# A change to a kernel

A Trainium2 kernel in Tile. Each change is traced through the code before it is run; then its result is given, and at the end why.

## The inputs

From the reference program:

~~~python
D_MODEL = 1024
BATCH = 1
SEQ = 1024
DEPTH = 1
GRID_W = 64
CTX_LEN = 256
LRU_WIDTH = 1280
LRU_BLOCKS = 16
LRU_BLOCK = LRU_WIDTH // LRU_BLOCKS
LRU_CONV = 4
LRU_C = 8.0
RWKV_HEAD = 64
RWKV_WIDTH = 1024
RWKV_HEADS = RWKV_WIDTH // RWKV_HEAD
LORA_W = 64
LORA_A = 64
LORA_G = 160
RWKV_IN = 3 * RWKV_WIDTH + 2 * LORA_W + 2 * LORA_A + LORA_G
N_IN = 2 * LRU_WIDTH + RWKV_IN + 2 * D_MODEL
D_FF = ((8 * D_MODEL // 3 + 255) // 256) * 256
RMS_EPS = 1e-6
GN_EPS = 64e-5
L2_EPS = 1e-12
kernel_name = 'hybrid_rglru_rwkv7_prefix_block'
~~~

The reference program's inputs, by name, type and shape:

~~~text
x: float32 [1, 1024, 1024]
c: float32 [1, 1024]
ctx: float32 [1, 256, 1024]
c_ctx: float32 [1024]
norm_mix_g: float32 [1, 1024]
norm_ffn_g: float32 [1, 1024]
w_mod: float32 [1, 1024, 6144]
b_mod: float32 [1, 6144]
w_in: float32 [1, 1024, 8096]
lru_conv_w: float32 [1, 2, 4, 1280]
lru_conv_b: float32 [1, 2, 1280]
lru_wa: float32 [1, 2, 16, 80, 80]
lru_ba: float32 [1, 2, 1280]
lru_wx: float32 [1, 2, 16, 80, 80]
lru_bx: float32 [1, 2, 1280]
lru_lambda: float32 [1, 2, 1280]
w_o_lru: float32 [1, 1280, 1024]
rwkv_mu: float32 [1, 2, 3488]
rwkv_w0: float32 [1, 2, 1024]
rwkv_w2: float32 [1, 2, 64, 1024]
rwkv_a0: float32 [1, 2, 1024]
rwkv_a2: float32 [1, 2, 64, 1024]
rwkv_g2: float32 [1, 160, 1024]
rwkv_k_k: float32 [1, 1024]
rwkv_k_a: float32 [1, 1024]
rwkv_r_k: float32 [1, 16, 64]
rwkv_ln_g: float32 [1, 1024]
rwkv_ln_b: float32 [1, 1024]
w_o_rwkv: float32 [1, 1024, 1024]
w_out: float32 [1, 1024, 1024]
w_ffn_in: float32 [1, 1024, 5632]
w_ffn_out: float32 [1, 2816, 1024]
norm_final_g: float32 [1024]
~~~

## The kernel

This version passes the check below. Parts that the changes do not touch are left out, as marked.

~~~python
import math
from contextlib import ExitStack
import concourse.bass as bass
import concourse.tile as tile
from concourse import mybir
from concourse._compat import with_exitstack
F32 = mybir.dt.float32
F32R = mybir.dt.float32r
AF = mybir.ActivationFunctionType
ALU = mybir.AluOpType
AX = mybir.AxisListType
PSUM = bass.MemoryType.PSUM
DRAM = bass.MemoryType.DRAM
P = 128
D = 1024
KD = D // P
SEQ = 1024
CTX = 256
T = SEQ + CTX
GRID_W = 64
ROWS = SEQ // GRID_W
LRU = 1280
LBLK = 16
LB = 80
NH = 16
NU = 2 * NH
NSTEP = T // 32
DFF = 2816
KF = DFF // P
# ... lines 30 to 32 left out
RMS_EPS = 1e-6
GN_EPS = 64e-5
L2_EPS = 1e-12
SEGS = ((0, 512), (512, 512), (1024, 256))
UX0, UY0, R0, K0, V0, WD0, AD0, GD0, GL0, GR0 = 0, 10, 20, 28, 36, 44, 45, 46, 47, 55
NOSYNC = mybir.DependencyInfo(mybir.DependencyClass.NoSync, mybir.DependencyReason.DATA)
class Ctx:
    act_last = None
    def act(self, *a, **b):
        ins = self.nc.scalar.activation(*a, **b).ins
        if self.act_last is not None:
            self.tc.add_manual_dep(ins, self.act_last, NOSYNC, reason="table order")
        self.act_last = ins.name
def bcast(ap, axis, n):
    a = ap.unsqueeze(axis)
    shape = list(a.shape)
    shape[axis] = n
    return a.to_broadcast(shape)
def split(nc, hi, lo, src, eng=None):
    nc.scalar.copy(hi, src)
    (eng or nc.vector).tensor_tensor(lo, src, hi.bitcast(F32), ALU.subtract)
def load_split(k, src, n, tag, eng=None):
    nc = k.nc
    raw = k.wpool.tile([P, n], F32, name="wraw_" + tag, tag="wraw", bufs=k.wbufs[0])
    nc.sync.dma_start(raw, src)
    hi = k.wpool.tile([P, n], F32R, name="whi_" + tag, tag="whi", bufs=k.wbufs[1])
    lo = k.wpool.tile([P, n], F32R, name="wlo_" + tag, tag="wlo", bufs=k.wbufs[1])
    split(nc, hi, lo, raw, eng)
    return hi, lo
def mm3(nc, out, wh, wl, xh, xl, first, last):
    nc.tensor.matmul(out, wh, xh, start=first, stop=False)
    nc.tensor.matmul(out, wh, xl, start=False, stop=False)
    nc.tensor.matmul(out, wl, xh, start=False, stop=last)
def rstd_all(k, pool, psum, src, n, tag, bufs=2):
    nc = k.nc
    sq = pool.tile([P, KD, n], F32, name="sq_" + tag, tag="sq", bufs=bufs)
    nc.scalar.activation(sq, src, AF.Square)
    ss = psum.tile([P, 512], F32, name="ss_" + tag, tag="ss", bufs=k.ssbufs)
    for kk in range(KD):
        nc.tensor.matmul(ss[:, 0:n], k.ones, sq[:, kk], start=(kk == 0), stop=(kk == KD - 1))
    rt = pool.tile([P, n], F32, name="rt_" + tag, tag="rt", bufs=2)
    nc.scalar.activation(rt, ss[:, 0:n], AF.Sqrt, bias=k.eps_rms, scale=1.0 / D)
    rs = pool.tile([P, n], F32, name="rs_" + tag, tag="rstd", bufs=5)
    nc.vector.reciprocal(rs, rt)
    return rs
def modulated(k, pool, src, rs, n, gs, sh, hi, lo, tag):
    nc = k.nc
    for kk in range(KD):
        t = pool(kk) if callable(pool) else pool.tile([P, n], F32, name=f"mt_{tag}_{kk}", tag="mt", bufs=4)
        nc.vector.scalar_tensor_tensor(t, src[:, kk], gs[:, kk:kk + 1], rs, ALU.mult, ALU.mult)
        nc.scalar.activation(hi[:, kk], t, AF.Identity, bias=sh[:, kk:kk + 1])
        nc.vector.scalar_tensor_tensor(lo[:, kk], t, sh[:, kk:kk + 1], hi[:, kk].bitcast(F32), ALU.add, ALU.subtract)
def adaln_pe(k, pool, psum, t, cs):
    nc = k.nc
    wm = pool.tile([P, 2, D], F32, name=f"wm{t}", tag="wm", bufs=2)
    nc.sync.dma_start(wm, k.A["w_mod"][t:t + 2].rearrange("t p f -> p t f"))
    ps = psum.tile([P, 2, 2], F32, name=f"psmod{t}", tag="psmod", bufs=2)
    for i in range(2):
        for kk in range(KD):
            nc.tensor.matmul(ps[:, i], wm[:, i, kk * P:(kk + 1) * P], k.csil[:, kk], start=(kk == 0), stop=(kk == KD - 1))
    nc.vector.tensor_tensor(k.modv[:, t:t + 2], ps, bcast(k.bmod[:, t:t + 2], 2, 2), ALU.add)
def adaln_dve(k, pool, csb, t, cs, n=2):
    nc = k.nc
    wm = pool.tile([P, n, D], F32, name=f"wmt{t}", tag="wmt", bufs=2 if n > 1 else 1)
    nc.sync.dma_start(wm, k.A["w_modT"][t - 8:t - 8 + n].rearrange("t p f -> p t f"))
    for i in range(n):
        for c in cs:
            scr = wm[:, i]
            if c < len(cs) - 1:
                scr = pool.tile([P, D], F32, name=f"scr{t}_{i}_{c}", tag="scr", bufs=1)
            nc.vector.scalar_tensor_tensor(scr, wm[:, i], 1.0, csb[:, c], ALU.mult, ALU.mult, accum_out=k.modv[:, t + i, c:c + 1])
    for c in cs:
        nc.vector.tensor_tensor(k.modv[:, t:t + n, c], k.modv[:, t:t + n, c], k.bmod[:, t:t + n], ALU.add)
def silu_rows(k, pool, n):
    csb = pool.tile([P, n, D], F32, name="csb")
    k.nc.sync.dma_start(csb, bcast(k.A["c_rows"][0:n], 0, P))
    k.nc.scalar.activation(csb, csb, AF.Silu)
    return csb
def small(k, name, shape, pool=None):
    t = (pool or k.cpool).tile(shape, F32, name="c_" + name)
    k.nc.sync.dma_start(t, k.A[name])
    return t
def phase0(k):
# ... lines 116 to 122 left out
    k.ones = k.cpool.tile([P, P], F32, name="ones")
    nc.gpsimd.memset(k.ones, 1.0)
    k.eps_rms = k.cpool.tile([P, 1], F32, name="eps_rms")
    nc.gpsimd.memset(k.eps_rms, RMS_EPS)
    k.eps_gn = k.cpool.tile([P, 1], F32, name="eps_gn")
    nc.gpsimd.memset(k.eps_gn, GN_EPS)
    k.csil = k.cpool.tile([P, KD, 2], F32, name="csil")
    nc.scalar.activation(k.csil, cc, AF.Silu)
    k.modv = k.cpool.tile([P, 48, 2], F32, name="modv")
def phase0_h(k):
    nc, A = k.nc, k.A
    with k.tc.tile_pool(name="p0", bufs=1) as pool, k.tc.tile_pool(name="ps0", bufs=1, space=PSUM) as ps:
        csb = silu_rows(k, pool, 2)
        xs, rs = [], []
        for s in range(5):
            xt = pool.tile([P, KD, 256], F32, name=f"xt{s}")
# ... lines 139 to 145 left out
        gs = k.cpool.tile([P, 2, KD], F32, name="gs_mix")
        sh = k.cpool.tile([P, 2, KD], F32, name="sh_mix")
# ... lines 148 to 153 left out
def inproj(k, m, ps, has_ctx, mt=P, src=None):
    nc = k.nc
    src = k.A["w_in"][m] if src is None else src
    outs = [(ps.tile([P, 512], F32, name=f"pin{m}_{c}", tag="in", bufs=k.inbufs)[0:mt, 0:w], c, w) for c, w in SEGS[0:3 if has_ctx else 2]]
    for f in range(2):
        n = KD // 2 * mt
        raw = k.wpool.tile([P, n], F32, name=f"wraw{m}_{f}", tag="wraw", bufs=2)
        nc.sync.dma_start(raw, src[:, f * n:(f + 1) * n])
        hi = k.wpool.tile([P, n], F32R, name=f"whi{m}_{f}", tag="whi", bufs=2)
        lo = k.wpool.tile([P, n], F32R, name=f"wlo{m}_{f}", tag="wlo", bufs=2)
# ... lines 164 to 170 left out
def phase_ux(k):
    nc = k.nc
    k.inbufs = 3
    with k.tc.tile_pool(name="pux", bufs=1) as pool, k.tc.tile_pool(name="psux", bufs=2, space=PSUM) as ps, \
            k.tc.tile_pool(name="pl1", bufs=1) as k.lpool1, k.tc.tile_pool(name="plru", bufs=4) as lp:
# ... lines 176 to 179 left out
        for m in range(10):
            outs = inproj(k, UX0 + m, ps, True)
            u = pool.tile([P, T], F32, name=f"ux{m}", tag="ux")
            ul = u[:, 0:SEQ].rearrange("p (r c) -> p r c", c=GRID_W)
            for q in range(2):
                nc.scalar.copy(ul[:, :, 32 * q:32 * q + 32], outs[q][0].rearrange("p (c r) -> p r c", r=ROWS))
            nc.scalar.copy(u[:, SEQ:T], outs[2][0])
            nc.sync.dma_start(k.ux_d[m * P:(m + 1) * P, :], u)
            while done < 1 + 11 * (m * P // LB - 1):
# ... lines 189 to 191 left out
        for q in range(NFILL):
# ... lines 193 to 196 left out
            for j in range(KD * q // NFILL, KD * (q + 1) // NFILL):
                outs = inproj(k, V0 + j, ps, True)
                with k.tc.high_priority(offset=1500):
                    zv = shift(k, pool, outs, V0 + j - R0, P, "ux")
                v_rows(k, pool, ps, zv, j)
        for _ in bg:
            pass
NFILL = 12
def plain(k, pool, ps, start=0):
    jobs = [(UY0 + i, k.uy_d, i) for i in range(10)]
    jobs += [(GL0 + i, k.gl_d, i) for i in range(8)] + [(GR0 + i, k.gr_d, i) for i in range(8)]
    for m, dst, i in jobs[start:]:
        for o, c, w in inproj(k, m, ps, False):
            u = pool.tile([P, 512], F32, name=f"ev{m}_{c}", tag="ev", bufs=1)
            k.nc.scalar.copy(u, o)
            k.nc.sync.dma_start(dst[i * P:(i + 1) * P, c:c + w], u)
        yield
def prio_next(k, g, off):
    with k.tc.high_priority(offset=off):
        next(g, None)
def lru_consts(k):
# ... lines 218 to 224 left out
    w = [k.lpool1.tile(n, F32, name=f"lt{i}") for i in range(5)]
# ... lines 226 to 238 left out
    k.cpos = k.lpool1.tile(n, F32, name="cpos")
    nc.vector.scalar_tensor_tensor(k.cpos, p, 2.0, ab, ALU.mult, ALU.add)
    nc.vector.tensor_scalar(k.cpos, k.cpos, 8.0, None, ALU.mult)
    k.cneg = k.lpool1.tile(n, F32, name="cneg")
    nc.vector.tensor_scalar(k.cneg, k.cpos, -1.0, None, ALU.mult)
UPAD = 3 + CTX + 3 + SEQ + 3
UQ = CTX + 3 + SEQ
LGB = (3, 4, 4, 6)
def lru_blocks(k, pool, ps):
    nc = k.nc
    ups = [k.lpool1.tile([LB, UPAD], F32, name=f"upad{i}") for i in range(2)]
# ... lines 250 to 253 left out
    def load(n):
        up = ups[n % 2]
        rows = slice(n * LB, (n + 1) * LB)
        nc.sync.dma_start(up[:, 3:3 + CTX], k.ux_d[rows, SEQ:T])
        nc.sync.dma_start(up[:, 6 + CTX:6 + CTX + SEQ], k.ux_d[rows, 0:SEQ])
        gw = pool.tile([LB, 2, 2, LB], F32, name=f"gw{n}", tag="gw", bufs=2)
        nc.sync.dma_start(gw, k.A["lru_w"][n])
        return up, gw
    def conv(n):
        up, gw = load(n)
        out = []
        for d in range(2):
            xc = pool.tile([LB, UQ], F32, name=f"lxc{n}_{d}", tag="lxc", bufs=LGB[3])
            tap = lambda j: up[:, j:j + UQ] if d == 0 else up[:, 6 - j:6 - j + UQ]
            nc.scalar.activation(xc, tap(3), AF.Identity, bias=k.lcb[:, n, d:d + 1], scale=k.lcw[:, n, d, 3:4])
            for j in range(3):
                nc.vector.scalar_tensor_tensor(xc, tap(j), k.lcw[:, n, d, j:j + 1], xc, ALU.mult, ALU.add)
            out.append([xc, gw])
        return out
# ... lines 273 to 275 left out
    nxt = conv(0)
    yield
    for n in range(LBLK + 1):
        cur, nxt = nxt, None
        if n + 1 < LBLK:
            nxt = conv(n + 1)
            yield
        if n < LBLK:
            gw = cur[0][1]
            sc = lambda v, d: v[:, n, d:d + 1]
            st = lambda nm, d, b: pool.tile([LB, UQ], F32, name=f"{nm}{n}_{d}", tag=nm, bufs=b)
            cur = [[cur[d][0], st("lg0", d, LGB[0]), st("lg1", d, LGB[1]), st("la", d, LGB[2])] for d in range(2)]
            for d in range(2):
                for g in range(2):
                    t = cur[d][1 + g]
                    for o, w in ((0, 1024), (1024, UQ - 1024)):
                        pg = ps.tile([LB, 1024], F32, name=f"pg{n}_{d}_{g}_{o}", tag="pg", bufs=2)
                        for q in range(0, w, 512):
                            e = min(512, w - q)
                            nc.tensor.matmul(pg[:, q:q + e], gw[:, g, d], cur[d][0][:, o + q:o + q + e], start=True, stop=True)
                        act(t[:, o:o + w], pg[:, 0:w], AF.Sigmoid, bias=sc(k.lba if g == 0 else k.lbx, d))
                    yield
            for d in range(2):
                xc, r, gi, a = cur[d]
                act(a, r, AF.Exp, scale=sc(k.cneg, d))
                act(r, r, AF.Tanh, scale=sc(k.cpos, d))
                nc.gpsimd.tensor_tensor(gi, gi, xc, ALU.mult)
                nc.gpsimd.tensor_tensor(xc, a, a, ALU.mult)
                nc.vector.scalar_tensor_tensor(xc, xc, 1.0, r, ALU.add, ALU.mult)
                yield
        if prev is not None:
            for d in range(2):
                act(prev[d][0], prev[d][0], AF.Sqrt)
            yield
            for d in range(2):
                s, _, gi, a = prev[d]
                h = a
                nc.vector.tensor_tensor(s, s, gi, ALU.mult)
                c0, l0 = slice(0, CTX), slice(CTX + 3, UQ)
                if d == 0:
                    nc.vector.tensor_tensor_scan(h[:, c0], a[:, c0], s[:, c0], 0.0, ALU.mult, ALU.add)
                    nc.vector.tensor_tensor_scan(h[:, l0], a[:, l0], s[:, l0], h[:, CTX - 1:CTX], ALU.mult, ALU.add)
                else:
                    rv = lambda v, q: v[:, q][:, ::-1]
                    nc.vector.tensor_tensor_scan(rv(h, c0), rv(a, c0), rv(s, c0), 0.0, ALU.mult, ALU.add)
                    nc.vector.tensor_tensor_scan(rv(h, l0), rv(a, l0), rv(s, l0), h[:, 0:1], ALU.mult, ALU.add)
                yield
            ho = prev[0][0]
            v = lambda h: h[:, CTX + 3:UQ].rearrange("p (r c) -> p r c", c=GRID_W)
            nc.vector.tensor_tensor(ho[:, 0:SEQ].rearrange("p (c r) -> p r c", r=ROWS), v(prev[0][3]), v(prev[1][3]), ALU.add)
            nc.sync.dma_start(k.lru_d[(n - 1) * LB:n * LB, :], ho[:, 0:SEQ])
            yield
        prev = cur
def shift(k, pool, outs, m, mt, tag, bufs=1):
    nc = k.nc
    n = T if len(outs) == 3 else SEQ
    z = pool.tile([mt, n], F32, name=f"z{m}", tag=tag, bufs=bufs)
    mu = k.mu[:, m] if m < 27 else k.mu2
    cm = k.cmu[:, m:m + 1] if m < 27 else k.cmu2
    for p, o, w in outs:
        nc.scalar.activation(z[:, o:o + w], p, AF.Identity, scale=cm[0:mt])
    for p, o, w in outs:
        r = min(w, SEQ - 1) if o == 0 else w - 1
        l = 0 if o == 512 else 1
        for x, y, c in ((slice(o + 1, o + 1 + r), slice(0, r), 0), (slice(o + l - 1, o + w - 1), slice(l, w), 1)):
            nc.vector.scalar_tensor_tensor(z[:, x], p[:, y], mu[0:mt, c:c + 1], z[:, x], ALU.mult, ALU.add)
    return z
def mu_consts(k):
    nc = k.nc
    k.mu = small(k, "mu", [P, 27, 2], k.hpool)
    k.mu2 = small(k, "mu2", [LORA_G2, 2], k.hpool)
    for n, mu, sh in (("cmu", k.mu, [P, 27]), ("cmu2", k.mu2, [LORA_G2, 1])):
        c = k.hpool.tile(sh, F32, name=n)
        flat = mu if len(mu.shape) == 3 else bcast(mu, 1, 1)
        nc.vector.tensor_reduce(c, flat, AX.X, ALU.add)
        nc.vector.tensor_scalar(c, c, -1.0, 1.0, ALU.mult, ALU.add)
        setattr(k, n, c)
def a2_consts(k):
    nc = k.nc
    k.blk2 = small(k, "blk2", [P, 2], k.c2pool)
    k.rkblk = small(k, "rkblk", [P, KD, 2], k.c2pool)
    k.kk_k = small(k, "rwkv_k_k", [P, KD], k.c2pool)
    k.ka = small(k, "rwkv_k_a", [P, KD], k.c2pool)
    k.ka1 = k.c2pool.tile([P, KD], F32, name="ka1")
    nc.vector.tensor_scalar(k.ka1, k.ka, -1.0, 1.0, ALU.mult, ALU.add)
    k.w0 = small(k, "rwkv_w0", [P, 2, KD], k.c2pool)
    k.a0 = small(k, "rwkv_a0", [P, 2, KD], k.c2pool)
def kk_norm(k, pool, ps, zk, j):
    nc = k.nc
    ss = ps.tile([P, 10, 2], F32, name=f"kss{j}", tag="aux")
    for o, n in SEGS:
        sq = pool.tile([P, 512], F32, name=f"ksq{j}_{o}", tag="ksq", bufs=2)
        nc.scalar.activation(sq[:, 0:n], zk[:, o:o + n], AF.Square, scale=k.kk_k[:, j:j + 1])
        for t in range(n // P):
            nc.tensor.matmul(ss[:, o // P + t], sq[:, t * P:(t + 1) * P], k.blk2, start=True, stop=True)
    rt = pool.tile([P, 10, 2], F32, name=f"krt{j}", tag="krt", bufs=1)
    nc.scalar.activation(rt, ss, AF.Sqrt)
    nc.vector.tensor_scalar(rt, rt, L2_EPS, None, ALU.max)
    rr = pool.tile([P, 10, 2], F32, name=f"krr{j}", tag="krr", bufs=1)
    nc.vector.reciprocal(rr, rt)
    kk = pool.tile([P, T], F32, name=f"kk{j}", tag="kk", bufs=2)
    for o, n in SEGS:
        rx = pool.tile([P, 4, 2, 64], F32, name=f"krx{j}_{o}", tag="ksq", bufs=2)
        nc.scalar.copy(rx[:, 0:n // P], bcast(rr[:, o // P:o // P + n // P], 3, 64))
        pb = ps.tile([P, 512], F32, name=f"kpb{j}_{o}", tag="aux")
        for t in range(n // P):
            nc.tensor.transpose(pb[:, t * P:(t + 1) * P], rx[:, t].rearrange("p a b -> p (a b)"), k.ident)
        nc.vector.scalar_tensor_tensor(kk[:, o:o + n], zk[:, o:o + n], k.kk_k[:, j:j + 1], pb[:, 0:n], ALU.mult, ALU.mult)
    return kk
def v_rows(k, pool, ps, zv, j):
    nc = k.nc
    for o, n in SEGS:
        nt = n // P
        vt = pool.tile([P, 4, P], F32, name=f"vt{j}_{o}", tag="vt")
        pv = ps.tile([P, 4, P], F32, name=f"pv{j}_{o}", tag="aux", bufs=1)
        for t in range(nt):
            nc.tensor.transpose(pv[:, t], zv[:, o + t * P:o + (t + 1) * P], k.ident)
        nc.scalar.copy(vt[:, 0:nt], pv[:, 0:nt])
        nc.sync.dma_start(k.v_d.rearrange("(t p) c -> p t c", p=P)[:, o // P:o // P + nt, j * P:(j + 1) * P], vt[:, 0:nt])
def step_of(d, c):
    lat = SEQ // 32
    c = c + 8 if c < lat else c - lat
    return c if d == 0 else (7 - c if c < 8 else 47 - c)
def steps(ap, d, c, n, by=1, base=0):
    a = step_of(d, c) - base
    return ap[a::(by if d == 0 else -by)][0:n]
WSEGS = ((1024, 0), (256, 512), (768,))
def wkv_operands(k, pool, ps, zr, zk, kk, j):
    nc = k.nc
    cs = slice(j * P, (j + 1) * P)
    n = 256
    k.bc = pool.tile([P, 32, 16, 2], F32, name=f"bc{j}", tag="bc", bufs=1)
    lw = pool.tile([P, 2, P], F32, name=f"lw{j}", tag="lw", bufs=2)
    for i, nm in enumerate(("rwkv_w2", "rwkv_a2")):
        nc.sync.dma_start(lw[:, i], k.A[nm][:, cs])
    def gates(o):
        sl = slice(o, o + n)
        Gs, as_ = [], []
        for d in range(2):
            G = k.gpad[d][k.gturn % 2]
            lo_, hi_ = (0, 64) if d == 0 else (1, 65)
            rs = slice(d * 64, d * 64 + 64)
            pz = ps.tile([P, 2, n], F32, name=f"pz{j}_{o}_{d}", tag="pz", bufs=1)
            nc.tensor.matmul(pz[:, 0], lw[rs, 0], k.wdT[rs, sl], start=True, stop=True)
            nc.tensor.matmul(pz[:, 1], lw[rs, 1], k.adT[rs, sl], start=True, stop=True)
            k.act(G[:, :, lo_:hi_], pz[:, 0].rearrange("p (a b) -> p a b", b=64), AF.Sigmoid, bias=k.w0[:, d, j:j + 1])
            a = pool.tile([P, n], F32, name=f"av{j}_{o}_{d}", tag="av", bufs=4)
            k.act(a, pz[:, 1], AF.Sigmoid, bias=k.a0[:, d, j:j + 1])
            f = G.rearrange("p a b -> p (a b)")
            if d == 0:
                nc.vector.tensor_tensor_scan(f[:, ::-1], k.reset[:, 1:261][:, ::-1], f[:, ::-1], 0.0, ALU.mult, ALU.add)
            else:
                nc.vector.tensor_tensor_scan(f, k.reset[:, 0:260], f, 0.0, ALU.mult, ALU.add)
            Gs.append(G)
            as_.append(a)
        k.gturn += 1
        return Gs, as_
    def operands(o, Gs, as_):
        lat = o < SEQ
        s0 = o // 64
        sl = slice(o, o + n)
        tl = lambda nm, d, b=4: pool.tile([P, n], F32, name=f"{nm}{j}_{o}_{d}", tag=nm, bufs=b)
        kds, kms = [], []
        for d in range(2):
            G, a = Gs[d], as_[d]
            ex, inc = (slice(1, 65), slice(0, 64)) if d == 0 else (slice(0, 64), slice(1, 65))
            ep = tl("ep", d)
            k.act(ep.rearrange("p (a b) -> p a b", b=64), G[:, :, ex], AF.Exp, scale=NEGC0)
            em = pool.tile([P, 4, 65], F32, name=f"em{j}_{o}_{d}", tag="em", bufs=4)
            k.act(em, G, AF.Exp, scale=C0)
            k.act(k.pdec[:, d, s0:s0 + 4, j], G[:, :, 0 if d == 0 else 64], AF.Exp, scale=NEGC0)
            kd = tl("kd%d" % d, d, 2)
            nc.scalar.activation(kd, a, AF.Identity, bias=k.ka1[:, j:j + 1], scale=k.ka[:, j:j + 1])
            (nc.gpsimd if 0 in POOLOPS else nc.vector).tensor_tensor(kd, kd, zk[:, sl], ALU.mult)
            kds.append(kd)
            kb = pool.tile([P, 4, 2, 2, 32], F32, name=f"kb{j}_{o}_{d}", tag="kb", bufs=3)
            kr = pool.tile([P, 4, 2, 2, 32], F32, name=f"kr{j}_{o}_{d}", tag="kr", bufs=3)
            c16 = lambda t: t.rearrange("p (a b) -> p a b", b=32)
            o16 = lambda t, x: t[:, :, :, x].rearrange("p e c s -> p (e c) s")
            (nc.gpsimd if 2 in POOLOPS else nc.vector).tensor_tensor(o16(kb, 0), c16(kd), c16(ep), ALU.mult)
            nc.vector.scalar_tensor_tensor(a, kk[:, sl], -1.0, a, ALU.mult, ALU.mult)
            (nc.gpsimd if 1 in POOLOPS else nc.vector).tensor_tensor(o16(kb, 1), c16(a), c16(ep), ALU.mult)
            s3 = lambda t: t.rearrange("p (e c s) -> p e c s", c=2, s=32)
            e3 = lambda w: em[:, :, w].rearrange("p e (c s) -> p e c s", s=32)
            nc.gpsimd.tensor_tensor(kr[:, :, :, 1], s3(kk[:, sl]), e3(inc), ALU.mult)
            if lat:
                nc.gpsimd.tensor_tensor(kr[:, :, :, 0], s3(zr[:, sl]), e3(ex), ALU.mult)
            else:
                nc.gpsimd.memset(o16(kr, 0), 0.0)
            for h in range(2):
                nc.sync.dma_start(steps(k.kr_d, d, o // 32, 8)[:, :, d * NH + 2 * j + h].rearrange("s p f -> p s f"),
                                  kr[64 * h:64 * h + 64].rearrange("p e c x s -> p (e c) (x s)"))
            km = pool.tile([P, 4, 2, P], F32, name=f"km{j}_{o}_{d}", tag="km", bufs=2)
            kmh = km.rearrange("p e x (h i) -> p e x h i", h=2)
            pt = ps.tile([P, 4, P], F32, name=f"pkt{j}_{o}_{d}", tag="aux")
            for e in range(4):
                nc.tensor.transpose(pt[:, e], kb[:, e].rearrange("p c x s -> p (c x s)"), k.ident)
            nc.scalar.copy(km[:, :, 0], pt)
            kms.append((km, kmh, kb, kr))
        fl = lambda t, h, e, c: t[64 * h:64 * h + 64, e, c].rearrange("p x s -> p (x s)")
        pm = ps.tile([P, 2, 2, 4, 64], F32, name=f"pm{j}_{o}", tag="pm", bufs=1)
        for d, (km, kmh, kb, kr) in enumerate(kms):
            for c in range(2):
                for e in range(4):
                    for h in range(2):
                        nc.tensor.matmul(pm[64 * c:64 * c + 64, h, d, e], fl(kb, h, e, c), fl(kr, h, e, c), start=True, stop=True)
            for c in range(2):
                g = slice(64 * d + 32 * c, 64 * d + 32 * c + 32)
                dst = k.bc[g, :, s0:s0 + 4] if lat else k.bcc[g, :, j % 4]
                nc.scalar.copy(dst.rearrange("s t e h -> s h e t"), pm[64 * c + 32:64 * c + 64, :, d, :, 32:64])
            nc.vector.tensor_tensor(kmh[:, :, 1].rearrange("p e h t -> p h e t"), pm[:, :, d], bcast(bcast(k.msk[:, d], 1, 4), 1, 2), ALU.mult)
            for c in range(2):
                nc.sync.dma_start(steps(k.kbm_d, d, o // 32 + c, 4, 2)[:, :, d * KD + j].rearrange("e r x f -> r e (x f)"),
                                  km[64 * c:64 * c + 64].rearrange("p e x f -> p e (x f)"))
        if lat:
            nc.gpsimd.tensor_tensor(kds[0], kds[0], kds[1], ALU.add)
            nc.gpsimd.tensor_tensor(kds[0], kds[0], zr[:, sl], ALU.mult)
            pbn = ps.tile([P, 2, 2], F32, name=f"pbn{j}_{o}", tag="aux")
            for t in range(2):
                nc.tensor.matmul(pbn[:, t], kds[0][:, t * P:(t + 1) * P], k.rkblk[:, j], start=True, stop=True)
            nc.vector.tensor_copy(k.bonus[:, o // P:o // P + 2, j], pbn)
    for grp in WSEGS:
        ready = [(o,) + gates(o) for o in grp]
        for r in ready:
            operands(*r)
            yield
def wkv_inverse(k, pool, bc, j, ctx):
    nc = k.nc
    nm = f"{j}_{int(ctx)}"
    tc = "c" if ctx else ""
    bpt = pool.tile([P, 32, 32], F32, name="bp" + nm, tag="bp" + tc, bufs=1)
    nc.vector.transpose(bpt[0:64], bc[0:64])
    nc.vector.transpose(bpt[64:P, :, ::-1], bc[64:P, ::-1, :])
    X = bc if ctx else pool.tile([P, 32, 32], F32, name="X" + nm, tag="X", bufs=1)
    nc.gpsimd.memset(X, 0.0)
    nc.gpsimd.memset(X.rearrange("p a b -> p (a b)")[:, ::33], 1.0)
    yield
    for t in range(31):
        m = 31 - t
        tmp = pool.tile([P, 256], F32, name=f"it{nm}_{t}", tag="itmp" + tc, bufs=1)
        tv = tmp[:, 0:m * (t + 1)].rearrange("p (a b) -> p a b", b=t + 1)
        nc.vector.tensor_tensor(tv, bpt[:, t + 1:32, t:t + 1].to_broadcast([P, m, t + 1]), X[:, t:t + 1, 0:t + 1].to_broadcast([P, m, t + 1]), ALU.mult)
        nc.vector.tensor_tensor(X[:, t + 1:32, 0:t + 1], X[:, t + 1:32, 0:t + 1], tv, ALU.add)
        if t % 8 == 7:
            yield
    xo = pool.tile([P, 32, 32], F32, name="xo" + nm, tag="bp" + tc, bufs=1)
    xv = xo.rearrange("p v t -> p t v")
    nc.vector.transpose(xv[0:64], X[0:64])
    nc.vector.transpose(xv[64:P, ::-1, :], X[64:P, :, ::-1])
    for g in range(4):
        d, c = g // 2, g % 2
        src = xo[32 * g:32 * g + 32]
        for i in range(4 if ctx else 1):
            jj = j - 3 + i if ctx else j
            ne = 4 if ctx else 16
            rows = (k.xc_d if ctx else k.x_d)[64 * d + 32 * ((jj % 4) // 2):][0:32].rearrange("p s f -> s p f")
            f0 = (jj // 4) * 128 + (jj % 2) * 64
            dst = steps(rows, d, (32 if ctx else 0) + c, ne, 2, 0 if ctx else 8)[:, :, f0:f0 + 64].rearrange("e p f -> p e f")
            nc.sync.dma_start(dst, src[:, 2 * ne * i:2 * ne * (i + 1)].rearrange("p (e h) t -> p e (h t)", h=2))
    yield
def phase_a2(k):
    nc = k.nc
    k.inbufs = 3
    with k.tc.tile_pool(name="pa2c", bufs=1) as cp, k.tc.tile_pool(name="pa2", bufs=2) as pool, \
            k.tc.tile_pool(name="pinv", bufs=1, side="right") as ip, \
            k.tc.tile_pool(name="psa2", bufs=2, space=PSUM) as ps:
        k.c2pool = cp
        a2_consts(k)
        k.pdec = cp.tile([P, 2, 20, KD], F32, name="pdec")
        k.reset = cp.tile([P, 261], F32, name="reset")
        nc.gpsimd.memset(k.reset, 1.0)
        nc.gpsimd.memset(k.reset[:, ::65], 0.0)
        k.gpad, k.gturn = [], 0
        for d in range(2):
            g = [cp.tile([P, 4, 65], F32, name=f"gpad{d}_{i}") for i in range(2)]
            for t in g:
                nc.gpsimd.memset(t[:, :, (64 if d == 0 else 0):][:, :, 0:1], 0.0)
            k.gpad.append(g)
        k.msk = cp.tile([P, 2, 64], F32, name="msk")
        nc.sync.dma_start(k.msk, k.A["wkv_mask"])
        k.bcc = cp.tile([P, 32, 4, 4, 2], F32, name="bcc")
        z = shift(k, cp, inproj(k, WD0, ps, True), WD0 - R0, P, "wdT")
        k.act(z, z, AF.Tanh)
        k.wdT = z
        k.adT = shift(k, cp, inproj(k, AD0, ps, True), AD0 - R0, P, "adT")
        gds = []
        for m, mt, src, rows, tag in ((GD0, P, None, slice(0, P), "X"), (28 + R0 - 1, LORA_G2, k.A["w_gd2"], slice(P, P + LORA_G2), "bp")):
            z = shift(k, pool, inproj(k, m, ps, False, mt, src), m - R0, mt, "zr", 2)
            k.act(z, z, AF.Sigmoid)
            g = ip.tile([mt, D], F32, name=f"g2_{m}", tag=tag)
            nc.sync.dma_start(g, k.A["rwkv_g2"][rows])
            gds.append((z, g))
        for t in range(8):
            for q in range(2):
                pg = ps.tile([P, 512], F32, name=f"pgate{t}_{q}", tag="in", bufs=k.inbufs)
                for i, (z, g) in enumerate(gds):
                    nc.tensor.matmul(pg, z[:, t * P:(t + 1) * P], g[:, q * 512:q * 512 + 512], start=(i == 0), stop=(i == 1))
                e = pool.tile([P, 512], F32, name=f"gate{t}_{q}", tag="ksq", bufs=2)
                nc.scalar.copy(e, pg)
                nc.sync.dma_start(k.gate_d[t * P:(t + 1) * P, q * 512:q * 512 + 512], e)
        fl = lambda b: b.rearrange("p t a b -> p t (a b)")
        invs, cinv = [], []
        def turn(n, *qs):
            for _ in range(n):
                for q in qs or (cinv, invs):
                    while q and next(q[0], 0) == 0:
                        q.pop(0)
        def prepare(j):
            zk = shift(k, pool, inproj(k, K0 + j, ps, True), K0 + j - R0, P, "zk", 2)
            zr = shift(k, pool, inproj(k, R0 + j, ps, False), j, P, "zr", 2)
            return zr, zk, kk_norm(k, pool, ps, zk, j)
        fill = plain(k, pool, ps, NFILL)
        nf, nd = 26 - NFILL, 0
        nxt = prepare(0)
        for j in range(KD):
            cur = nxt
            for i, _ in enumerate(wkv_operands(k, pool, ps, *cur, j)):
                if i == 0 and j + 1 < KD:
                    nxt = prepare(j + 1)
                if i == 0 and j % 4 == 3:
                    cinv.append(wkv_inverse(k, ip, k.bcc.rearrange("p t a b c -> p t (a b c)"), j, True))
                if j < KD - 1:
                    turn(2)
                else:
                    turn(LASTN, cinv)
                while nd < nf * (5 * j + i + 1) // 38:
                    next(fill, None)
                    nd += 1
            turn(100, cinv)
            turn(100)
            invs.append(wkv_inverse(k, ip, fl(k.bc), j, False))
            turn(1)
        turn(100)
        nc.sync.dma_start(k.pd_d, k.pdec.rearrange("p d e j -> p (d e j)"))
def interleave(main, nmain, bg, nbg):
    done = 0
    for i, _ in enumerate(main):
        while done < nbg * (i + 1) // nmain:
            prio_next(k, bg, 400)
            done += 1
    for _ in bg:
        pass
NRING = 3
ORDER = ([8, 9] + list(range(8)), [9, 8] + list(range(7, -1, -1)))
def wkv_setup(k):
    nc, bp = k.nc, k.bp
    z = lambda n, sh: bp.tile(sh, F32, name=n)
    k.ska = [z(f"ska{i}", [P, NU, 64]) for i in range(NRING)]
    k.skb = [z(f"skb{i}", [P, NU, 64]) for i in range(NRING)]
    for i, t in enumerate(k.ska):
        (nc.vector.tensor_copy if i % 2 else nc.scalar.copy)(t[0:64], bcast(k.ident[0:64, 0:64], 1, NU))
    k.xbd = [z(f"xbd{i}", [P, 8, 4, 32]) for i in range(2)]
    for t in k.xbd:
        nc.gpsimd.memset(t, 0.0)
    k.tvu = [[z(f"tvu{a}_{i}", [P, 2, 8, 64]) for i in range(2)] for a in range(2)]
    k.pb = z("pb", [P, 2, 20, KD])
    for d in range(2):
        nc.sync.dma_start(k.pb[64 * d:64 * d + 64].rearrange("p h e j -> p h (e j)"),
                          k.pd_d[:, d * 20 * KD:(d + 1) * 20 * KD].rearrange("(h p) f -> p h f", p=64))
    k.xc = {}
def chunk(s, d):
    return ORDER[d][s // 4], (s % 4 if d == 0 else 3 - s % 4)
def pair(ap, i0, i1):
    return ap[i0:i1 + 1:i1 - i0] if i1 > i0 else ap[i0::i1 - i0][0:2]
def chunk_id(s, d):
    b, c = chunk(s, d)
    return 4 * b + c
def new_tvu(k, s, a):
    nc = k.nc
    src = pair(k.v_d.rearrange("(c s) f -> c s f", s=32), chunk_id(s, 0), chunk_id(s, 1))
    t = k.tvu[a][s % 2]
    nc.sync.dma_start(t[64:96].rearrange("p d h i -> p d (h i)"), src[:, :, a * 512:a * 512 + 512].rearrange("d s f -> s d f"))
    return t
def wkv_load(k, s):
    nc = k.nc
    ska, skb = k.ska[s % NRING], k.skb[s % NRING]
    if s % 4 == 0:
        xc = k.bpool.tile([P, 4, 2, 4, 32], F32, name=f"xc{s}", tag="xc", bufs=2)
        nc.sync.dma_start(xc.rearrange("p n a v t -> p (n a v t)"), (k.x_d[:, s - 8:s - 4] if s >= 8 else k.xc_d[:, s:s + 4]).rearrange("p s f -> p (s f)"))
        k.xc[s // 4] = xc
    nc.sync.dma_start(skb[0:64].rearrange("p u f -> p (u f)"), k.kr_d[s].rearrange("r u f -> r (u f)"))
    for x, t in ((1, skb), (0, ska)):
        nc.sync.dma_start(t[64:P].rearrange("p (u h) f -> p u (h f)", h=2), k.kbm_d[s][:, :, x])
def wkv_chain(k, a):
    nc, pool, ps = k.nc, k.bpool, k.psb
    def mm(*a, **b):
        k.pe_last = nc.tensor.matmul(*a, **b, start=True, stop=True).ins.name
    def copy(out, src):
        (nc.vector.tensor_copy if k.turn % 5 in COPYD else nc.scalar.copy)(out, src)
        k.turn += 1
    unit = lambda d, i: d * NH + a * 8 + i
    units = [(v, g, slice(32 * g, 32 * g + 32), g // 2, (g % 2) * 4 + v) for v in range(4) for g in range(4)]
    def outputs(s, tvu):
        if s < 8:
            return
        skb = k.skb[s % NRING]
        py = ps.tile([P, 4, 64], F32, name=f"py{s}_{a}", tag="py", bufs=1)
        for v, g, gr, d, i in units:
            mm(py[gr, v], skb[:, unit(d, i), 0:32], tvu[:, d, i])
        ys = pool.tile([P, 256], F32, name=f"ys{s}_{a}", tag="ys", bufs=4)
        copy(ys, py.rearrange("p v i -> p (v i)"))
        for d in range(2):
            r = 32 * chunk_id(s, d)
            for h in range(2):
                g = 2 * d + h
                c = a * 512 + h * 256
                nc.sync.dma_start(k.y_d[d, r:r + 32, c:c + 256], ys[32 * g:32 * g + 32])
    cur, nxt, prev = None, new_tvu(k, 0, a), None
    nc.vector.memset(nxt[0:64], 0.0)
    for t in k.tvu[a]:
        nc.vector.memset(t[96:P], 0.0)
    for s in range(NSTEP):
# ... lines 688 to 697 left out
        t = ps.tile([P, 2, 4, 64], F32, name=f"ru{s}_{a}", tag="ru", bufs=2)
        for v, g, gr, d, i in units:
            mm(t[gr, 0, v], skb[:, unit(d, i), 32:64], tvu[:, d, i])
        r = pool.tile([P, 4, 64], F32, name=f"rs{s}_{a}", tag="rs", bufs=2)
        copy(r, t[:, 0])
        yield
        if a == 0:
# ... lines 705 to 710 left out
        for g in range(4):
            copy(tvu[96:P, g // 2, g % 2 * 4:g % 2 * 4 + 4], t[32 * g:32 * g + 32, 1])
        yield
        if nxt is not None:
            pn = ps.tile([P, 8, 64], F32, name=f"pn{s}_{a}", tag="pn", bufs=2)
# ... lines 716 to 718 left out
            for d in range(2):
                h = slice(64 * d, 64 * d + 64)
                nt = nxt[0:64, d]
                if s % 2 == 0:
                    copy(nt, pn[h])
                else:
                    b1, c1 = chunk(s + 1, d)
                    pv = k.pb[h, :, b1 * 2 + c1 // 2, a * 4:a * 4 + 4].rearrange("p h j -> p j h")
                    nc.vector.tensor_tensor(nt.rearrange("p (j h) i -> p j h i", h=2), pn[h].rearrange("p (j h) i -> p j h i", h=2), bcast(pv, 3, 64), ALU.mult)
        yield
        if a == 1:
# ... lines 730 to 734 left out
def lru_out(k, pool, ps):
    nc, A = k.nc, k.A
    for q in range(2):
        sl = slice(q * 512, q * 512 + 512)
        hs = []
        for i in range(10):
            r = slice(i * P, (i + 1) * P)
            h = pool.tile([P, 512], F32, name=f"lh{q}_{i}", tag="lh", bufs=2)
            u = pool.tile([P, 512], F32, name=f"lu{q}_{i}", tag="lu", bufs=2)
# ... lines 744 to 747 left out
            hi = pool.tile([P, 512], F32R, name=f"lhi{q}_{i}", tag="lhi", bufs=10)
            lo = pool.tile([P, 512], F32R, name=f"llo{q}_{i}", tag="llo", bufs=10)
            split(nc, hi, lo, h, nc.gpsimd)
            hs.append((hi, lo))
        for o in range(KD):
            raw = pool.tile([P, 10 * P], F32, name=f"olr{q}_{o}", tag="olr", bufs=1)
            nc.sync.dma_start(raw, A["w_o_lru"][o])
            whi = pool.tile([P, 10 * P], F32R, name=f"olh{q}_{o}", tag="olh", bufs=2)
            wlo = pool.tile([P, 10 * P], F32R, name=f"oll{q}_{o}", tag="oll", bufs=2)
            for c in (slice(0, 5 * P), slice(5 * P, 10 * P)):
                split(nc, whi[:, c], wlo[:, c], raw[:, c], nc.gpsimd)
            g = pool.tile([P, 512], F32, name=f"olg{q}_{o}", tag="olg", bufs=2)
            nc.sync.dma_start(g, k.gl_d[o * P:(o + 1) * P, sl])
            k.act(g, g, AF.Sigmoid)
            p = ps.tile([P, 512], F32, name=f"pol{q}_{o}", tag="fl", bufs=2)
            for i in range(10):
                c = slice(i * P, (i + 1) * P)
                hi, lo = hs[i]
                for x, (w, h) in enumerate(((whi, hi), (whi, lo), (wlo, hi))):
                    ins = nc.tensor.matmul(p, w[:, c], h, start=(i + x == 0), stop=(i == 9 and x == 2)).ins
                    if k.pe_after is not None:
                        k.tc.add_manual_dep(ins, k.pe_after, NOSYNC, reason="pace")
# ... lines 770 to 774 left out
LASTN = 2
TAIL = 45
FILLAT = (3, 7)
COPYD = (1, 3)
CTXW = 1
POOLOPS = (0, 1)
def phase_b(k):
    tc = k.tc
    k.gnp = k.root.enter_context(tc.tile_pool(name="gnp", bufs=1, side="right"))
    with tc.tile_pool(name="olp", bufs=1) as op, tc.tile_pool(name="bp", bufs=1) as k.bp, \
            tc.tile_pool(name="bpool", bufs=1) as k.bpool, tc.tile_pool(name="psb", bufs=1, space=PSUM) as k.psb, \
            tc.tile_pool(name="pso", bufs=1, space=PSUM) as pso:
# ... lines 787 to 789 left out
        for _ in range(FILL0):
# ... lines 791 to 796 left out
        for s in range(NSTEP + 1):
            for i, a in enumerate((0, 0, 1, 0, 1, 1, 0, 1)):
                if s == 0 and i in (2, 4) or s == NSTEP and i not in (1, 2, 4):
                    continue
# ... lines 801 to 816 left out
        for _ in back:
            pass
        while True:
            k.pe_after = k.pe_last
            if next(fill, 0) == 0:
                break
        k.pe_after = None
def adaln_rest(k, pool, t0, n):
    nc, A = k.nc, k.A
    csb = pool.tile([P, D], F32, name=f"csb{t0}", tag="csb")
    nc.sync.dma_start(csb, bcast(A["c_rows"][0], 0, P))
    nc.scalar.activation(csb, csb, AF.Silu)
    for t in range(t0, t0 + n):
        wm = k.gnp.tile([P, D], F32, name=f"wmr{t}", tag="big", bufs=GBUFS)
        nc.sync.dma_start(wm, A["w_modT"][t - 8])
        nc.vector.scalar_tensor_tensor(wm, wm, 1.0, csb, ALU.mult, ALU.mult, accum_out=k.modv[:, t, 0:1])
        nc.vector.tensor_tensor(k.modv[:, t, 0:1], k.modv[:, t, 0:1], k.bmod[:, t:t + 1], ALU.add)
        yield
HALVES = ((2, 3, 4, 5), (0, 1, 6, 7))
HSEGS = (((256, 0, 512),), ((0, 0, 256), (768, 256, 256)))
def half_load(k, half, dst, src):
    for t, c, w in HSEGS[half]:
        k.nc.sync.dma_start(dst[..., c:c + w], src[..., t:t + w])
def norms(k, pool, ps):
    k.lng, k.lnb = [pool.tile([P, D], F32, name="c_" + n, tag="rows", bufs=2) for n in ("lng", "lnb")]
    k.nc.sync.dma_start(k.lng, k.A["rwkv_ln_g"])
    k.nc.sync.dma_start(k.lnb, k.A["rwkv_ln_b"])
    for tb, last in ((3, 27), (4, 27), (2, 31), (5, 31), (1, 35), (6, 35)):
        while k.step < last:
            yield
        yield from group_norm(k, pool, ps, tb)
GBUFS = 7
def group_norm(k, pool, ps, tb, out=None):
# ... lines 850 to 853 left out
    big = lambda nm: pool.tile([P, NH, 64], F32, name=f"{nm}{tb}", tag="big", bufs=GBUFS)
    sm = lambda nm: pool.tile([P, NH], F32, name=f"{nm}{tb}", tag=nm, bufs=1)
# ... lines 856 to 859 left out
    yield
    nc.gpsimd.tensor_tensor(v, v, bcast(k.bonus[:, tb].rearrange("p j h -> p (j h)"), 2, 64), ALU.mult)
    nc.gpsimd.tensor_tensor(flat(v), flat(v), k.lnb, ALU.add)
    nc.gpsimd.tensor_tensor(v, v, g, ALU.mult)
# ... lines 864 to 880 left out
    yield
    nc.vector.tensor_tensor(y, y, bcast(rs, 2, 64), ALU.mult)
    yield
    nc.vector.tensor_tensor(y, y, g, ALU.mult)
# ... lines 885 to 887 left out
    for q in range(2):
# ... lines 889 to 893 left out
        pt = ps.tile([P, 4, P], F32, name=f"prw{tb}_{q}", tag="gn", bufs=k.gnbufs)
        for j in range(4):
            nc.tensor.transpose(pt[:, j], flat(y)[:, (4 * q + j) * P:(4 * q + j + 1) * P], k.ident)
        split(nc, hi, lo, pt)
        for x, t in enumerate((hi, lo)):
            if out is None:
                nc.sync.dma_start(k.rw_d[half, x, :, 4 * q:4 * q + 4, col:col + P], t.bitcast(F32))
        yield
def proj(k, ps, name, w, nk, xs):
    nc = k.nc
    p = ps.tile([P, 512], F32, name=name, tag="mm", bufs=6)
    for kk in range(nk):
        c = slice(kk * P, (kk + 1) * P)
        mm3(nc, p, w[0][:, c], w[1][:, c], xs[0](kk), xs[1](kk), kk == 0, kk == nk - 1)
    return p
def pieces(k, nm, tag, bufs):
    pool = k.hap if tag == "ha" else k.xp
    return [pool.tile([P, KD, 512], F32R, name=nm + x, tag=tag, bufs=bufs) for x in ("hi", "lo")]
def rwkv_weight(k, half, o):
    return load_split(k, k.A["w_o_rwkv"][o], D, f"or{half}_{o}", k.nc.gpsimd)
def rwkv_out(k, half, rhl, mhl, back, ready):
    nc, pool = k.nc, k.c1p
    for o in range(KD):
        w = ready.pop(0) if ready else rwkv_weight(k, half, o)
        rows = slice(o * P, (o + 1) * P)
        g = pool.tile([P, 512], F32, name=f"gr{half}_{o}", tag="gg", bufs=2)
        t = pool.tile([P, 512], F32, name=f"gt{half}_{o}", tag="gt", bufs=2)
# ... lines 921 to 928 left out
def mix_out(k, half, mhl, back):
    for o in range(KD):
        w = load_split(k, k.A["w_out"][o], D, f"wo{half}_{o}", k.nc.gpsimd)
        p = proj(k, k.ps, f"pwo{half}_{o}", w, KD, (lambda i: mhl[0][:, i], lambda i: mhl[1][:, i]))
        x = k.x1[:, o, half * 512:half * 512 + 512]
        k.nc.vector.scalar_tensor_tensor(x, p, k.modv[:, 16 + o, 0:1], x, ALU.mult, ALU.add)
        back(o)
def phase_c1(k):
    nc, A, tc = k.nc, k.A, k.tc
    r0 = pieces(k, "r0", "ha", 2)
    k.x1 = k.xp.tile([P, KD, SEQ], F32, name="x1")
    r1 = pieces(k, "r1", "hb", 4)
    gens = [group_norm(k, k.gnp, k.ps, tb, r1) for tb in (0, 7)]
    def advance(n):
        for _ in range(n):
            while gens and next(gens[0], 0) == 0:
                gens.pop(0)
# ... lines 946 to 951 left out
    with tc.tile_pool(name="c1p", bufs=1) as k.c1p:
        m0 = pieces(k, "m0", "hb", 4)
        mod = adaln_rest(k, k.c1p, 16, 24)
        def first(o):
            advance(8)
            if o == 2:
                for x in range(2):
                    nc.sync.dma_start(r1[x][:, :, P:3 * P].bitcast(F32), k.rw_d[1, x, :, :, P:3 * P])
            if o >= 4:
                i = (o - 4) * 2
                for half in range(2):
                    half_load(k, half, k.x1[:, i:i + 2, half * 512:half * 512 + 512], A["xT"][:, i:i + 2])
        def more(n):
            def go(o):
                for _ in range(n):
                    next(mod, None)
            return go
# ... lines 969 to 973 left out
        for _ in mod:
            pass
    nrm = k.gnp
    k.gs = nrm.tile([P, KD], F32, name="gs_ffn")
    nc.vector.tensor_scalar(k.gs, k.modv[:, 32:40, 0], 1.0, None, ALU.add)
    nc.vector.tensor_tensor(k.gs, k.gs, k.gffn, ALU.mult)
    k.sh = nrm.tile([P, KD], F32, name="sh_ffn")
# ... lines 981 to 984 left out
def modt(k, box, kk, tag):
    if kk % 4 == 0:
        box[0] = k.gnp.tile([P, 4, 256], F32, name=f"mt_{tag}_{kk}", tag="big", bufs=GBUFS)
    return box[0][:, kk % 4]
def rstd_x1(k, sl, tag):
    nc = k.nc
    ss = k.ps.tile([P, 512], F32, name="ss_" + tag, tag="ss", bufs=1)
    for q in range(2):
        sq = k.gnp.tile([P, 4, 256], F32, name=f"sq_{tag}_{q}", tag="big", bufs=GBUFS)
        nc.scalar.activation(sq, k.x1[:, 4 * q:4 * q + 4, sl], AF.Square)
        for i in range(4):
            nc.tensor.matmul(ss[:, 0:256], k.ones, sq[:, i], start=(q + i == 0), stop=(q == 1 and i == 3))
    rt = k.gnp.tile([P, 256], F32, name="rt_" + tag, tag="rt", bufs=1)
    nc.scalar.activation(rt, ss[:, 0:256], AF.Sqrt, bias=k.eps_rms, scale=1.0 / D)
    rs = k.gnp.tile([P, 256], F32, name="rs_" + tag, tag="rstd", bufs=2)
    nc.vector.reciprocal(rs, rt)
    return rs
def ffn_norm(k, half):
    h = pieces(k, f"h{half}", "hb", 4)
    for s in range(2):
        sl, ho = slice(half * 512 + s * 256, half * 512 + s * 256 + 256), slice(s * 256, s * 256 + 256)
        rs = rstd_x1(k, sl, f"f{half}_{s}")
        mt = lambda kk, box=[None]: modt(k, box, kk, f"f{half}_{s}")
        modulated(k, mt, k.x1[:, :, sl], rs, 256, k.gs, k.sh, h[0][:, :, ho], h[1][:, :, ho], f"f{half}_{s}")
    return h
FGROUPS = ((0, 4), (4, 4), (8, 4), (12, 4), (16, 3), (19, 3))
def phase_c2(k):
    nc, A, tc = k.nc, k.A, k.tc
    with tc.tile_pool(name="pc2f", bufs=2) as pool:
        def up(f, i, ws, q, ah, al):
            xs = (lambda j: k.h[q][0][:, j], lambda j: k.h[q][1][:, j])
            pg, pu = [proj(k, k.ps, f"pf{n}{f}_{q}", w, KD, xs) for n, w in zip("gu", ws)]
            a = pool.tile([P, 512], F32, name=f"sil{f}_{q}", tag="sil")
            nc.scalar.activation(a, pg, AF.Silu)
            nc.vector.tensor_tensor(a, a, pu, ALU.mult)
            split(nc, ah[:, 2 * i + q], al[:, 2 * i + q], a)
        def down(o, q, w, nf, ah, al, f0):
            p = proj(k, k.ps, f"pfo{f0}_{o}_{q}", w, nf, (lambda j: ah[:, 2 * j + q], lambda j: al[:, 2 * j + q]))
            x = k.x1[:, o, q * 512:q * 512 + 512]
            nc.vector.scalar_tensor_tensor(x, p, k.modv[:, 40 + o, 0:1], x, ALU.mult, ALU.add)
        for _ in adaln_rest(k, pool, 40, 8):
# ... lines 1026 to 1046 left out
def phase_out(k, half):
    nc = k.nc
    for s in range(2):
# ... lines 1050 to 1053 left out
        for q in range(2):
            xn = k.gnp.tile([P, 4, 256], F32, name=f"xo{c}_{q}", tag="big", bufs=GBUFS)
# ... lines 1056 to 1059 left out
def scratch(k):
    d = k.dpool
    t = lambda n, s: d.tile(s, F32, name=n)
# ... lines 1063 to 1078 left out
def tile_hybrid_block(ctx: ExitStack, tc: tile.TileContext, A, out, stop=None, dump=None):
    k = Ctx()
    k.tc, k.nc, k.A, k.out = tc, tc.nc, A, out
    pool = lambda *a, **b: ctx.enter_context(tc.tile_pool(*a, **b))
# ... lines 1083 to 1085 left out
    def end(name, **arrs):
        if dump is not None and stop == name:
            for n, a in ((n, arrs[n]) for n in dump):
                k.nc.sync.dma_start(dump[n], a)
        return stop == name
    k.ssbufs = 2
    phase0(k)
    with ExitStack() as ha:
        k.hpool = hp = ha.enter_context(tc.tile_pool(name="hpool", bufs=1))
        k.hhi = hp.tile([P, KD, T], F32R, name="hhi")
        k.hlo = hp.tile([P, KD, T], F32R, name="hlo")
        k.wpool = ha.enter_context(tc.tile_pool(name="wpool", bufs=2))
# ... lines 1098 to 1103 left out
        k.bonus = k.cpool.tile([P, 8, 8, 2], F32, name="bonus")
        phase_a2(k)
        if end("a2", gate=k.gate_d, v=k.v_d, kr=k.kr_d, bonus=k.bonus, pd=k.pd_d):
            return
    k.root = ctx
# ... lines 1109 to 1116 left out
    k.ps = pool(name="psc", bufs=1, space=PSUM)
# ... lines 1118 to 1122 left out
def unlayout(r):
    import numpy as np
    return np.ascontiguousarray(np.asarray(r).T.reshape(GRID_W, ROWS, D).transpose(1, 0, 2).reshape(1, SEQ, D))
# ... lines 1126 to 1130 left out
    def ktiles(a):
        return ca(a.reshape(-1, P, a.shape[1]).transpose(1, 0, 2))
    def wtiles(w):
        kin, n = w.shape
        return ca(w.reshape(kin // P, P, n // P, P).transpose(2, 1, 0, 3).reshape(n // P, P, kin))
    def cols(v):
        return ca(v.reshape(-1, P).T)
# ... lines 1138 to 1190 left out
_INS = ['x', 'c', 'ctx', 'c_ctx', 'norm_mix_g', 'norm_ffn_g', 'w_mod', 'b_mod', 'w_in', 'lru_conv_w', 'lru_conv_b',
# ... lines 1192 to 1194 left out
def kernel(**inputs):
# ... lines 1196 to 1202 left out
    for name, a in layout({n: inputs[n] for n in _INS}).items():
        a = _np.ascontiguousarray(a)
        arrays[f"in_{name}_dram"] = a
        args[name] = nc.dram_tensor(f"in_{name}_dram", a.shape, _mybir.dt.from_np(a.dtype), kind="ExternalInput").ap()
    out = nc.dram_tensor("out_0_dram", (D, SEQ), F32, kind="ExternalOutput").ap()
    with _tile.TileContext(nc, schedule_with_timeline_sim=True) as tc:
        tile_hybrid_block(tc, args, out)
    r = _run(nc, [arrays], core_ids=[0])
    return unlayout(r.results[0]["out_0_dram"])
~~~

## The check

Each version is built for the chip and then run in the instruction-level simulator with its race detector on. The run must end, and the outputs must be finite and agree with the reference within bounds. A version can fail by a data race, a semaphore race, a deadlock, NaN or inf, wrong values, a read of memory that it has not written, or a refusal by the build. The simulator fills memory that was never written with NaN and refuses most reads of bytes that still belong to an earlier tile. Tile gives a tile its slot at its first write; tiles of one tag take their slots in the order in which the code first writes them, while other ready work may be reordered; a deadlock over slots is found when the kernel is built.

## Change 1, to the kernel above

~~~diff
--- before.py
+++ after.py
@@ -473,17 +473,17 @@
             nc.scalar.copy(km[:, :, 0], pt)
             kms.append((km, kmh, kb, kr))
         fl = lambda t, h, e, c: t[64 * h:64 * h + 64, e, c].rearrange("p x s -> p (x s)")
-        pm = ps.tile([P, 2, 2, 4, 64], F32, name=f"pm{j}_{o}", tag="pm", bufs=1)
         for d, (km, kmh, kb, kr) in enumerate(kms):
-            for c in range(2):
+            pm = ps.tile([P, 2, 4, 64], F32, name=f"pm{j}_{o}_{d}", tag="pm", bufs=2)
+            for h in range(2):
                 for e in range(4):
-                    for h in range(2):
-                        nc.tensor.matmul(pm[64 * c:64 * c + 64, h, d, e], fl(kb, h, e, c), fl(kr, h, e, c), start=True, stop=True)
+                    for c in range(2):
+                        nc.tensor.matmul(pm[64 * c:64 * c + 64, h, e], fl(kb, h, e, c), fl(kr, h, e, c), start=True, stop=True)
             for c in range(2):
                 g = slice(64 * d + 32 * c, 64 * d + 32 * c + 32)
                 dst = k.bc[g, :, s0:s0 + 4] if lat else k.bcc[g, :, j % 4]
-                nc.scalar.copy(dst.rearrange("s t e h -> s h e t"), pm[64 * c + 32:64 * c + 64, :, d, :, 32:64])
-            nc.vector.tensor_tensor(kmh[:, :, 1].rearrange("p e h t -> p h e t"), pm[:, :, d], bcast(bcast(k.msk[:, d], 1, 4), 1, 2), ALU.mult)
+                nc.scalar.copy(dst.rearrange("s t e h -> s h e t"), pm[64 * c + 32:64 * c + 64, :, :, 32:64])
+            nc.vector.tensor_tensor(kmh[:, :, 1].rearrange("p e h t -> p h e t"), pm, bcast(bcast(k.msk[:, d], 1, 4), 1, 2), ALU.mult)
             for c in range(2):
                 nc.sync.dma_start(steps(k.kbm_d, d, o // 32 + c, 4, 2)[:, :, d * KD + j].rearrange("e r x f -> r e (x f)"),
                                   km[64 * c:64 * c + 64].rearrange("p e x f -> p e (x f)"))
~~~

### Trace

1. The hunk inside `operands` of `wkv_operands`, in order:
 - `pm` moves into the `d` loop. It shrinks from `[P, 2, 2, 4, 64]` to `[P, 2, 4, 64]`, its name gains `_{d}`, and tag "pm" goes from `bufs=1` to `bufs=2`.
 - The matmul nest goes from c, e, h to h, e, c. The output becomes `pm[64 * c:64 * c + 64, h, e]`.
 - The ScalarE copy reads `pm[64 * c + 32:64 * c + 64, :, :, 32:64]`.
 - The VectorE mask product reads the whole of `pm`.

2. Space. Old `pm`: 2·2·4·64 = 1024 fp32 = 4096 bytes, two banks times one buffer. New: 512 fp32 = 2048 bytes, one bank times two buffers. In pool `psa2`, "in" has 3, "aux" the pool's 2, "pz" 1 (2·256 fp32 = 2 KiB) and "pm" 2, which makes 8 of 8 banks. The total is unchanged, and each matmul of 64 columns stays within one bank.

3. Shapes of the readers. `dst` is `[32, 32, 4, 2]` over (s, t, e, h), rearranged to `[32, 2, 4, 32]`; the source slice is `[32, 2, 4, 32]` in (h, e, t). They agree. For the product, `k.msk[:, d]` is `[P, 64]`, then `[P, 4, 64]`, then `[P, 2, 4, 64]`, equal to `pm`. Only one product input is PSUM. Both match.

4. Are all bytes of `pm` written before they are read? For each d, h in 0..1, e in 0..3 and c in 0..1 give 16 matmuls. Each writes 64 partitions by 64 columns at column 256h + 64e. Two c values cover 128 partitions and the eight (h, e) pairs cover 512 columns, so all is written. Each matmul has `start=True, stop=True`, so clearing has_written bits over the bank costs no partial sum.

5. Slots. For o=1024, d=0 takes one slot and d=1 the other. The next o's d=0 needs the first slot back, after two ScalarE copies and one product. Those need `km`, `k.bc` or `k.bcc`, and `k.msk`, none of which waits on a later `pm`. No slot cycle appears, and Tile orders the cross-engine reuse.

6. Which part of the PE array does each matmul use? `fl(kb, h, e, c)` is `t[64 * h:64 * h + 64, ...]`: K=64 rows starting at partition 0 or 64. So h is the row tile and c, through the output start partition, the column tile. The four positions are (0,0), (0,64), (64,0), (64,64).

7. Which bank did each row tile write before? In the old tile the h stride is 2·4·64 = 512 fp32 = 2048 bytes. Thus h=0 wrote one bank and h=1 the other, for both d, and row tiles never met in a bank.

8. And now? The h stride is 4·64 = 256 fp32 = 1 KiB, inside a single 2 KiB bank. For d=0, trips 1 to 8 are row tile 0 into columns 0-255; trips 9 to 16 are row tile 64 into columns 256-511 of the same bank. The two new buffers separate d, not h.

9. Does the new order keep them apart? Trip 7 is (h0,e3,c0), trip 8 (h0,e3,c1), trip 9 (h1,e0,c0), trip 10 (h1,e0,c1). Trips 8 and 9 write different quadrants. Trips 8 and 10 both write partitions 64-127, from disjoint row groups; so do 7 and 9 on partitions 0-63. The Trainium skill's TensorE page says matmuls on different array tiles run concurrently, starts about 4 ns apart. In-order start and completion therefore does not stop trip 10 from writing while trip 8 still streams.

10. Does anything else order them? Both are TensorE writes to one Tile tile, with no reader between the h=0 and h=1 groups. Tile gives such a pair queue order only, which is not enough across row tiles. The Trainium skill's PSUM page says different row tiles must not access one bank at the same time, that software must synchronise them, and that a collision raises an error or spoils sums. Disjoint columns do not help, since the collision is per bank and quadrant. The grouping by h cuts the crossings to one boundary per tile but leaves that boundary unguarded.

11. Other places: `pz` also switches row tile with d in one slot, but `k.act` reads of the first tile stand between, giving a cross-engine wait. The second `pm` of a group lies in another bank from the first.

12. Shapes, space, coverage and slots all close. The remaining fault is the h=0 to h=1 boundary in each `pm` tile, met first at j=0, o=1024, d=0. It is an unordered pair of PE writes to the same PSUM bank and quadrants, so the expected failure is a PSUM bank conflict reported as a data race. The residual doubt is whether the detector treats a single boundary as concurrent.

Verdict before the run: it fails with a data race (chance of passing: 17 in 100).

### Result

The version failed with a data race.

~~~text
PsumBankConflict: PSUM bank conflict (core 0): PE WRITE(pm0_1024_0_5109) and the earlier PE WRITE(pm0_1024_0_5109) both use PSUM bank 6, partitions 0-31, and nothing orders them: the earlier instruction is PE instruction #2695 and engine PE is only synchronized with PE instructions through #2672. PSUM collision: two Tensor Engine matmuls from different row tiles (stationary operands at SBUF partitions 0 and 64, tiling mode 64x64) write the same PSUM bank quadrant (partitions 0-63 and 0-63) without ordering. The PE array runs different row tiles of one tiling mode concurrently; on trn2 this is NRT error 1004 (PSUM_COLLISION) at 4 or more fp32 columns per matmul and silently wrong sums at 1-2 columns.
Prior Instruction I-5116 :  PE Matmult out=[dt.float32@pm0_1024_0_5109_set+192:[[512, 64], [1, 64]]] in=[dt.float32@kr0_1024_0_5070_set+384:[[512, 64], [1, 64]], dt.float32@kb0_1024_0_5069_set+384:[[512, 64], [1, 64]]] start_tensor_calc=True stop_tensor_calc=True tile_size=(64, 64) tile_position=(0, 0) 
Current Instruction I-5118 :  PE Matmult out=[dt.float32@pm0_1024_0_5109_set+256:[[512, 64], [1, 64]]] in=[dt.float32@kr0_1024_0_5070_set+32768:[[512, 64], [1, 64]], dt.float32@kb0_1024_0_5069_set+32768:[[512, 64], [1, 64]]] start_tensor_calc=True stop_tensor_calc=True tile_size=(64, 64) tile_position=(64, 0) 
~~~

## Trying a fix

Steps 8 to 10 found it. Column 192 of I-5116 is h=0, e=3 at (0, 0); column 256 of I-5118 is h=1, e=0 at (64, 0). Both lie in bank 6. The 1 KiB h stride must give way to one PSUM tile per h.

~~~diff
--- before.py
+++ after.py
@@ -475,14 +475,14 @@
         fl = lambda t, h, e, c: t[64 * h:64 * h + 64, e, c].rearrange("p x s -> p (x s)")
         for d, (km, kmh, kb, kr) in enumerate(kms):
-            pm = ps.tile([P, 2, 4, 64], F32, name=f"pm{j}_{o}_{d}", tag="pm", bufs=2)
             for h in range(2):
+                pm = ps.tile([P, 4, 64], F32, name=f"pm{j}_{o}_{d}_{h}", tag="pm", bufs=2)
                 for e in range(4):
                     for c in range(2):
-                        nc.tensor.matmul(pm[64 * c:64 * c + 64, h, e], fl(kb, h, e, c), fl(kr, h, e, c), start=True, stop=True)
-            for c in range(2):
-                g = slice(64 * d + 32 * c, 64 * d + 32 * c + 32)
-                dst = k.bc[g, :, s0:s0 + 4] if lat else k.bcc[g, :, j % 4]
-                nc.scalar.copy(dst.rearrange("s t e h -> s h e t"), pm[64 * c + 32:64 * c + 64, :, :, 32:64])
-            nc.vector.tensor_tensor(kmh[:, :, 1].rearrange("p e h t -> p h e t"), pm, bcast(bcast(k.msk[:, d], 1, 4), 1, 2), ALU.mult)
+                        nc.tensor.matmul(pm[64 * c:64 * c + 64, e], fl(kb, h, e, c), fl(kr, h, e, c), start=True, stop=True)
+                for c in range(2):
+                    g = slice(64 * d + 32 * c, 64 * d + 32 * c + 32)
+                    dst = k.bc[g, :, s0:s0 + 4] if lat else k.bcc[g, :, j % 4]
+                    nc.scalar.copy(dst.rearrange("s t e h -> s h e t")[:, h], pm[64 * c + 32:64 * c + 64, :, 32:64])
+                nc.vector.tensor_tensor(kmh[:, :, 1].rearrange("p e h t -> p h e t")[:, h], pm, bcast(k.msk[:, d], 1, 4), ALU.mult)
             for c in range(2):
                 nc.sync.dma_start(steps(k.kbm_d, d, o // 32 + c, 4, 2)[:, :, d * KD + j].rearrange("e r x f -> r e (x f)"),
~~~

Each `pm` tile now takes matmuls of one row tile only, and two live tiles never share a bank. Reuse of a slot waits for two ScalarE copies and one VectorE product, which follow its matmuls. A 1 KiB tile pads to one bank, so two buffers keep the total at 8. The readers use matching `[32, 4, 32]` and `[P, 4, 64]` shapes. The main risk is the indexing after `rearrange`, a form that the kernel already uses elsewhere. Chance of passing: 91 in 100.

The patched version passed the check.

The run confirms that a separate `pm` tile for each `h` removes the conflict and that the indexing after `rearrange` is accepted; the patched version was not run on a chip. The patch cures the fault. It keeps two buffers of one bank each and the order h, e, c, but the tile now fills only half of its bank and the buffer per d is given up: the `pm` tile of d=1 and a given `h` now waits for the readers of the d=0 tile of the same `h`. The printed code shows no other place to mend.

## Why change 1 failed

The deciding rule stands in the message and in the Trainium skill's PSUM page: different row tiles of one tiling mode run concurrently and must not write one bank quadrant unordered.

Before the change, the `h` step in `pm` was exactly one bank, so each row tile kept its own bank whatever the order of the matmuls.

A chip would be harmed too: at 64 columns per matmul, message and page both give error 1004. The failing version was not run on a chip.

The trace in hindsight. The forecast of the trace was right. Steps 7 to 10 decided it, and they hold. The message names trips 7 and 9, a pair that step 9 listed alongside trips 8 and 10.

Recounted: 16 matmuls per tile, 3 + 2 + 1 + 2 = 8 banks, and columns 0-255 against 256-511 all hold.

The result settles step 12's doubt: the detector does treat one unguarded boundary as concurrent. No step's finding leaned on left-out lines. The trace named no second fault, and the runs showed none; step 11's closure of `pz` is not contradicted by the patched version, which leaves those lines alone and passes.

To carry over. When a PSUM tile filled by matmuls with K below 128 is resized or re-indexed, recompute in bytes which bank each row tile (the operands' start partition) writes. Two row tiles of one tiling mode in the same bank quadrant need a wait or an explicit drain between them, even with disjoint columns and even if they are adjacent at only one boundary. Otherwise give each row tile its own bank.
